# A change to a kernel

A Trainium2 kernel in Tile for eight cores. Each change is traced through the code before it is run; then its result is given, and at the end why.

## The inputs

From the reference program:

~~~python
D_MODEL = 1024
BATCH = 1
SEQ = 1024
DEPTH = 1
CHUNK = 64
Q_BLOCK = 128
PLE_DIM = 256
DEEPNORM_ALPHA = (2 * DEPTH) ** 0.25
DEEPNORM_BETA = (8 * DEPTH) ** -0.25
LN_EPS = 1e-5
RMS_EPS = 1e-6
MIX_WIDTH = D_MODEL
HEAD_DIM = 64
POOL_WIDTH = MIX_WIDTH // 4
POOL_GROUPS = 4
POOL_GROUP_DIM = POOL_WIDTH // POOL_GROUPS
POOL_WINDOWS = (2, 4, 8, 16)
SSD_WIDTH = 3 * MIX_WIDTH // 8
SSD_HEADS = SSD_WIDTH // HEAD_DIM
SSD_GROUPS = 2
SSD_STATE = 128
SSD_CONV = 4
SSD_XBC_WIDTH = SSD_WIDTH + 2 * SSD_GROUPS * SSD_STATE
SB_WIDTH = MIX_WIDTH - POOL_WIDTH - SSD_WIDTH
SB_HEADS = SB_WIDTH // HEAD_DIM
COL_POOL = 0
COL_Z = COL_POOL + POOL_WIDTH
COL_XBC = COL_Z + SSD_WIDTH
COL_DT = COL_XBC + SSD_XBC_WIDTH
COL_Q = COL_DT + SSD_HEADS
COL_K = COL_Q + SB_WIDTH
COL_V = COL_K + SB_WIDTH
IN_COLS = COL_V + SB_WIDTH
D_FF = ((8 * D_MODEL // 3 + 255) // 256) * 256
FFN_CONV = 3
kernel_name = 'hybrid_pool_ssd_stickbreak_deepnorm_trunk'
~~~

The reference program's inputs, by name, type and shape, before any split over the cores:

~~~text
x: bfloat16 [1, 1024, 1024]
p: bfloat16 [1, 1, 1024, 256]
w_in: bfloat16 [1, 1024, 2694]
pool_w: bfloat16 [1, 4, 64, 64]
pool_scale: bfloat16 [1, 256]
ssd_conv_w: bfloat16 [1, 4, 896]
ssd_conv_b: bfloat16 [1, 896]
ssd_dt_bias: bfloat16 [1, 6]
ssd_a_log: bfloat16 [1, 6]
ssd_d: bfloat16 [1, 6]
ssd_norm_w: bfloat16 [1, 384]
w_out: bfloat16 [1, 1024, 1024]
ln1_g: bfloat16 [1, 1024]
ln1_b: bfloat16 [1, 1024]
ffn_w_up: bfloat16 [1, 1024, 5632]
ffn_conv_w: bfloat16 [1, 3, 5632]
ffn_conv_b: bfloat16 [1, 5632]
ffn_w_down: bfloat16 [1, 2816, 1024]
ln2_g: bfloat16 [1, 1024]
ln2_b: bfloat16 [1, 1024]
ple_w_gate: bfloat16 [1, 1024, 1024]
ple_w_proj: bfloat16 [1, 256, 1024]
~~~

## The kernel

This version passes the check below.

~~~python
from contextlib import ExitStack
import concourse.bass as bass
import concourse.tile as tile
from concourse import mybir
from concourse.libnrt import CoreAddress, get_dma_mask_from_physical, logical_to_physical_core_id
BF = mybir.dt.bfloat16
F32 = mybir.dt.float32
ACT = mybir.ActivationFunctionType
OP = mybir.AluOpType
GROUPS = [list(range(8))]
ALPHA = 2.0 ** 0.25
NEG = -1.0e30
DEP = mybir.DependencyInfo(mybir.DependencyClass.Sync, mybir.DependencyReason.DATA)
_DUMP = ()
def input_shard_spec():
    return {}
def kernel(tc, ins, outs):
    nc = tc.nc
    es = ExitStack()
    ds = bass.ds
    pid_s = nc.sync.partition_id()
    pid_v = nc.vector.partition_id()
    pid_a = nc.scalar.partition_id()
    cst = es.enter_context(tc.sbuf_pool(name="cst", bufs=1))
    wts = es.enter_context(tc.sbuf_pool(name="wts", bufs=1))
    dmp = [0]
    def dump(name, ap, parts=128):
        if name not in _DUMP:
            return
        n = 1
        for d in ap.shape[1:]:
            n *= d
        t = cst.tile([128, 1024], BF, name="dump")
        nc.vector.memset(t[:], 0.0)
        dst = t[0:parts, 0:n]
        names = "abcd"[: len(ap.shape) - 1]
        if len(names) > 1:
            kw = {c: ap.shape[i + 1] for i, c in enumerate(names)}
            dst = dst.rearrange("p (%s) -> p %s" % (" ".join(names), " ".join(names)), **kw)
        nc.vector.tensor_copy(dst, ap)
        nc.sync.dma_start(out=outs[0][0, dmp[0] * 128:(dmp[0] + 1) * 128, :], in_=t[:])
        dmp[0] += 1
    def exchange(out_ap, in_ap, repeat=None, rearrange=None, stream=None):
        with tc.collective(replica_groups=GROUPS, shared_outs=[out_ap], sems=1, stream=stream) as cc:
            inc = cc.remote_dma_broadcast_einops(
                out_ap, in_ap, remote_sem=cc.sems[0], repeat=repeat, rearrange=rearrange)
            cc.wait_inc(cc.sems[0], inc, acquire=[out_ap])
    def after(inst, *earlier):
        for e in earlier:
            tc.add_manual_dep(inst.ins, e.ins.name, DEP, reason="load order")
    pre = []
    def load(out, in_, *gates, depth=4):
        d = nc.sync.dma_start(out=out, in_=in_)
        after(d, *gates)
        if len(pre) >= depth:
            after(d, pre[-depth])
        pre.append(d)
        return d
    x = ins["x"][0]
    win = ins["w_in"][0].rearrange("(k p) c -> p k c", p=128)
    xkv = cst.tile([128, 1024], BF, name="xkv")
    xtok = cst.tile([128, 1024], BF, name="xtok")
    xhal = cst.tile([32, 1024], BF, name="xhal")
    ms = ExitStack()
    ET = mybir.EngineType
    ms.enter_context(tc.manual_schedule(engines={ET.PE, ET.Activation, ET.DVE, ET.Pool, ET.SP}))
    mx = ExitStack()
    mxp = mx.enter_context(tc.sbuf_pool(name="mxp", bufs=1))
    wi = ExitStack()
    wip = wi.enter_context(tc.sbuf_pool(name="wip", bufs=1, side="right"))
    wxa = wip.tile([128, 8, 512], BF, name="wxa")
    wxb = wip.tile([128, 8, 384], BF, name="wxb")
    wdt = wip.tile([128, 8, 6], BF, name="wdt")
    wk = wip.tile([128, 8, 384], BF, name="wk")
    wv = wip.tile([128, 8, 384], BF, name="wv")
    wq = wip.tile([128, 8, 384], BF, name="wq")
    wp = wip.tile([128, 8, 256], BF, name="wp")
    dg = wip.tile([128, 28, 128], BF, name="dg", tag="dgz")
    prmc = cst.tile([28, 128], BF, name="prmc")
    prm = cst.tile([21, 128], BF, name="prm")
    cbr = mxp.tile([128, 896], BF, name="cbr")
    nc.vector.memset(cbr[:], 0.0)
    hp = cst.tile([128, 3, 6], BF, name="hp")
    pwb = cst.tile([128, 2, 128], BF, name="pwb")
    rows = lambda h: h[:].flatten().rearrange("(t p) -> t p", p=128)
    mhalf = cst.tile([128, 2], F32, name="mhalf")
    nc.vector.memset(mhalf[:], -0.5)
    warm = cst.tile([128, 2], F32, name="warm")
    nc.scalar.activation(warm[:], mhalf[:], ACT.Softplus)
    nc.scalar.dma_start(out=xhal[0:16, :], in_=x[ds((pid_a * 64 + 1008) % 1024, 16), :])
    nc.scalar.dma_start(out=xhal[16:32, :], in_=x[ds(pid_a * 64 + 496, 16), :])
    nc.scalar.dma_start(out=prmc[:], in_=rows(ins["ssd_conv_w"]))
    for i, n in enumerate(("ssd_dt_bias", "ssd_a_log")):
        nc.scalar.dma_start(out=hp[:, i, :], in_=ins[n][0].partition_broadcast(128))
    nc.scalar.dma_start(out=cbr[0:1, :], in_=ins["ssd_conv_b"][0:1, :])
    nc.scalar.dma_start(out=wdt[:], in_=win[:, :, 1536:1542])
    nc.sync.dma_start(out=wxa[:, 0:4, :], in_=win[:, 0:4, 640:1152])
    nc.sync.dma_start(out=xtok[0:64, :], in_=x[ds(pid_s * 64, 64), :])
    nc.sync.dma_start(out=xtok[64:128, :], in_=x[ds(pid_s * 64 + 512, 64), :])
    nc.sync.dma_start(out=wxa[:, 4:8, :], in_=win[:, 4:8, 640:1152])
    nc.sync.dma_start(out=wxb[:], in_=win[:, :, 1152:1536])
    nc.sync.dma_start(out=xkv[:], in_=x[ds(pid_s * 128, 128), :])
    nc.sync.dma_start(out=wk[:], in_=win[:, :, 1926:2310])
    nc.sync.dma_start(out=wv[:], in_=win[:, :, 2310:2694])
    nc.sync.dma_start(out=wq[:], in_=win[:, :, 1542:1926])
    nc.sync.dma_start(out=wp[:], in_=win[:, :, 0:256])
    nc.sync.dma_start(out=hp[:, 2, :], in_=ins["ssd_d"][0].partition_broadcast(128))
    nc.sync.dma_start(out=prm[0:2, :], in_=rows(ins["pool_scale"]))
    nc.sync.dma_start(out=prm[2:5, :], in_=rows(ins["ssd_norm_w"]))
    nc.sync.dma_start(out=prm[5:13, :], in_=rows(ins["ln1_g"]))
    nc.sync.dma_start(out=prm[13:21, :], in_=rows(ins["ln1_b"]))
    wrm = mxp.tile([128, 512], BF, name="wrm")
    nc.vector.memset(wrm[:], 0.0)
    ident = cst.tile([128, 128], BF, name="ident")
    nc.gpsimd.memset(ident[:], 1.0)
    nc.gpsimd.affine_select(out=ident[:], in_=ident[:], compare_op=OP.is_equal, fill=0.0,
                            base=0, pattern=[[-1, 128]], channel_multiplier=1)
    nones = cst.tile([128, 128], BF, name="nones")
    nc.vector.memset(nones[:], -1.0)
    ones = cst.tile([128, 128], F32, name="ones")
    nc.vector.memset(ones[:], 1.0)
    ahi = 1.1875
    al = cst.tile([128, 2, 128], BF, name="al")
    for i, v in enumerate((ahi, ALPHA - ahi)):
        nc.gpsimd.tensor_scalar(al[:, i, :], ident[:], v, None, OP.mult)
    idh = cst.tile([128, 128], BF, name="idh")
    nc.gpsimd.tensor_scalar(idh[:], ident[:], 0.5, None, OP.mult)
    hrow = cst.tile([128, 128], BF, name="hrow")
    nc.vector.memset(hrow[:], 0.5)
    blk = cst.tile([128, 2], F32, name="blk")
    nc.vector.memset(blk[:], 0.0)
    nc.vector.memset(blk[0:64, 0:1], 1.0)
    nc.vector.memset(blk[64:128, 1:2], 1.0)
    nzt = cst.tile([128, 8], F32, name="nzt")
    nc.vector.memset(nzt[:], 1.0)
    nc.vector.memset(nzt[:, 0:1], 0.0)
    nz = cst.tile([128, 1], F32, name="nz")
    nc.vector.tensor_copy(nz[:], nzt[:, ds(pid_v, 1)])
    iz = cst.tile([128, 1], F32, name="iz")
    nc.vector.tensor_scalar(iz[:], nz[:], -1.0, 1.0, OP.mult, OP.add)
    qz = mxp.tile([128, 3, 2, 128], BF, name="qz")
    nc.vector.memset(qz[0:64, :, 1, :], 0.0)
    nc.vector.memset(qz[64:128, :, 0, :], 0.0)
    hsend = mxp.tile([128, 8, 2, 48], BF, name="hsend")
    nc.vector.memset(hsend[:, 0, 0, :], 0.0)
    acc3 = mxp.tile([128, 768], BF, name="acc3")
    accv = acc3[:].rearrange("p (h c) -> p h c", c=128)
    nc.vector.memset(accv[:, :, 0:64], 0.0)
    m1 = cst.tile([128, 128], F32, name="m1")
    nc.gpsimd.affine_select(out=m1[:], in_=ones[:], compare_op=OP.is_gt, fill=0.0,
                            base=0, pattern=[[-1, 128]], channel_multiplier=1)
    nc.gpsimd.memset(m1[64:128, 0:64], 0.0)
    m2 = cst.tile([128, 128], F32, name="m2")
    nc.gpsimd.affine_select(out=m2[:], in_=ones[:], compare_op=OP.is_ge, fill=0.0,
                            base=0, pattern=[[1, 128]], channel_multiplier=-1)
    nc.gpsimd.memset(m2[0:64, 64:128], 0.0)
    ngm = cst.tile([128, 128], BF, name="ngm")
    nc.gpsimd.memset(ngm[:], 0.0)
    nc.gpsimd.affine_select(out=ngm[:], in_=ngm[:], compare_op=OP.is_ge, fill=NEG,
                            base=0, pattern=[[1, 128]], channel_multiplier=-1)
    nc.gpsimd.memset(ngm[0:64, 64:128], NEG)
    wtab = cst.tile([128, 896], BF, name="wtab")
    nc.gpsimd.memset(wtab[:], 0.0)
    nc.gpsimd.affine_select(out=wtab[:], in_=wtab[:], compare_op=OP.is_gt, fill=NEG,
                            base=-384, pattern=[[1, 896]], channel_multiplier=-1)
    ntri = cst.tile([128, 128], BF, name="ntri")
    nc.gpsimd.memset(ntri[:], -1.0)
    nc.gpsimd.affine_select(out=ntri[:], in_=ntri[:], compare_op=OP.is_ge, fill=0.0,
                            base=0, pattern=[[-1, 128]], channel_multiplier=1)
    cnt = cst.tile([128, 2, 64], F32, name="cnt")
    nc.gpsimd.iota(cnt[:], pattern=[[0, 2], [1, 64]], base=1, channel_multiplier=0,
                   allow_small_or_imprecise_dtypes=True)
    nc.gpsimd.memset(pwb[:], 0.0)
    for g in range(4):
        o = 64 * (g % 2)
        nc.sync.dma_start(out=pwb[o:o + 64, g // 2, o:o + 64], in_=ins["pool_w"][0, g])
    psu = es.enter_context(tc.psum_pool(name="psu", bufs=2))
    psm = es.enter_context(tc.psum_pool(name="psm", bufs=3))
    pso = es.enter_context(tc.psum_pool(name="pso", bufs=1))
    def pt(shape, dt=F32, name="m"):
        return psm.tile(shape, dt, name=name, tag="m")
    def spin(n):
        w = psu.tile([128, 512], F32, name="spin", tag="u")
        for i in range(n):
            nc.tensor.matmul(w[:], lhsT=wrm[:, 0:128], rhs=wrm[:], start=True, stop=True)
    spin(8)
    xT = mxp.tile([128, 8, 2, 80], BF, name="xT")
    pab = [pt([128, 4, 2, 64], BF) for i in range(2)]
    for k in range(8):
        nc.tensor.transpose(pab[k // 4][:, k % 4, :, :].rearrange("p b t -> p (b t)"), xtok[:, k * 128:(k + 1) * 128], ident[:])
    p1 = pt([128, 8, 32], BF)
    for k in range(8):
        nc.tensor.transpose(p1[:, k, :], xhal[:, k * 128:(k + 1) * 128], ident[0:32, 0:32])
    xTm = mxp.tile([128, 8, 128], BF, name="xTm")
    for b in range(2):
        nc.vector.tensor_copy(xT[:, 0:4, b, 16:80], pab[0][:, :, b, :])
        nc.scalar.copy(xT[:, 4:8, b, 16:80], pab[1][:, :, b, :])
    nc.vector.tensor_scalar(xT[:, :, 0, 0:16], p1[:, :, 0:16], nz[:], None, OP.mult)
    nc.vector.tensor_copy(xT[:, :, 1, 0:16], p1[:, :, 16:32])
    nc.vector.tensor_copy(xTm[:].rearrange("p k (b t) -> p k b t", b=2), xT[:, :, :, 16:80])
    pcv = pt([128, 28], BF)
    nc.tensor.transpose(pcv[:], prmc[:], ident[0:28, 0:28])
    spin(3)
    pcc = cst.tile([128, 28], F32, name="pcc")
    nc.vector.tensor_copy(pcc[:], pcv[:])
    dg = wip.tile([128, 28, 128], BF, name="dg", tag="dgz")
    diag = lambda e, j, t: e.tensor_scalar(dg[:, j * 7 + t, :], ident[:], pcc[:, j * 7 + t:j * 7 + t + 1], 0.5, OP.mult, OP.mult)
    for t in range(5, 7):
        for j in range(4):
            diag(nc.gpsimd, j, t)
    for t in range(2):
        for j in range(4):
            diag(nc.vector, j, t)
    for t in range(2, 5):
        for j in range(4):
            diag(nc.vector, j, t)
    u = mxp.tile([128, 7, 2, 67], BF, name="u")
    for t0, eng in ((0, nc.scalar.copy), (3, nc.vector.tensor_copy), (6, nc.scalar.copy)):
        nt = min(3, 7 - t0)
        pxb = pt([128, 3, 2, 67])
        for i in range(nt):
            t = t0 + i
            wx = wxa[:, :, t * 128:(t + 1) * 128] if t < 4 else wxb[:, :, t * 128 - 512:t * 128 - 384]
            for k in range(8):
                nc.tensor.matmul(pxb[:, i, :, :], lhsT=wx[:, k, :], rhs=xT[:, k, :, 13:80],
                                 start=k == 0, stop=k == 7)
        eng(u[:, t0:t0 + nt, :, :], pxb[:, 0:nt, :, :])
    xkT = mxp.tile([128, 8, 128], BF, name="xkT")
    pxk = [psu.tile([128, 4, 128], BF, name="pxk", tag="u") for i in range(2)]
    for k in range(8):
        nc.tensor.transpose(pxk[k // 4][:, k % 4, :], xkv[:, k * 128:(k + 1) * 128], ident[:])
    nc.vector.tensor_copy(xkT[:, 0:4, :], pxk[0][:])
    nc.scalar.copy(xkT[:, 4:8, :], pxk[1][:])
    pdt = pt([128, 6])
    for k in range(8):
        nc.tensor.matmul(pdt[:], lhsT=xTm[:, k, :], rhs=wdt[:, k, :], start=k == 0, stop=k == 7)
    dtr = mxp.tile([128, 6], F32, name="dtr")
    nc.vector.tensor_add(dtr[:], pdt[:], hp[:, 0, :])
    dt = mxp.tile([128, 6], F32, name="dt")
    nc.scalar.activation(dt[:], dtr[:], ACT.Softplus)
    ea_log = mxp.tile([128, 6], F32, name="ea_log")
    nc.scalar.activation(ea_log[:], hp[:, 1, :], ACT.Exp)
    adt = mxp.tile([128, 6], F32, name="adt")
    nc.vector.scalar_tensor_tensor(adt[:], dt[:], -1.0, ea_log[:], OP.mult, OP.mult)
    adt2 = mxp.tile([128, 2, 6], F32, name="adt2")
    for b in range(2):
        nc.vector.tensor_scalar(adt2[:, b, :], adt[:], blk[:, b:b + 1], None, OP.mult)
    adtM = mxp.tile([128, 6, 128], F32, name="adtM", tag="adtM")
    nc.gpsimd.tensor_tensor(adtM[:], m2[:].unsqueeze(1).to_broadcast([128, 6, 128]),
                            adt[:].unsqueeze(2).to_broadcast([128, 6, 128]), OP.mult)
    kvE = mxp.tile([128, 8, 768], BF, name="kvE")
    srecv = mxp.tile([128, 8, 108], F32, name="srecv")
    hprev = mxp.tile([128, 8, 2, 48], BF, name="hprev")
    ce = ExitStack()
    cc = ce.enter_context(tc.collective(replica_groups=GROUPS, shared_outs=[kvE[:], srecv[:], hprev[:]], sems=3))
    def send(i, out_ap, in_ap, **kw):
        inc = cc.remote_dma_broadcast_einops(out_ap, in_ap, remote_sem=cc.sems[i], **kw)
        cc.wait_inc(cc.sems[i], inc, acquire=[out_ap])
    kvs = mxp.tile([128, 768], BF, name="kvs")
    pk = pt([128, 3, 128])
    for m in range(3):
        for k in range(8):
            nc.tensor.matmul(pk[:, m, :], lhsT=wk[:, k, m * 128:(m + 1) * 128], rhs=xkT[:, k, :],
                             start=k == 0, stop=k == 7)
    nc.vector.tensor_copy(kvs[:, 0:384].rearrange("p (m q) -> p m q", m=3), pk[:])
    cmask = cst.tile([128, 4, 64], BF, name="cmask")
    for j in range(4):
        nc.vector.tensor_copy(cmask[:, j, :], wtab[:, ds(pid_v * 64 + (384 - 128 * j), 64)])
    inv = cst.tile([128, 2, 2, 64], F32, name="inv")
    for t in range(2):
        for hf in range(2):
            w = float((2, 4, 8, 16)[2 * t + hf])
            s = slice(64 * hf, 64 * hf + 64)
            nc.vector.tensor_scalar_min(cnt[s, t, :], cnt[s, t, :], w)
            nc.vector.memset(inv[s, t, :, :], 1.0 / w)
    icnt = cst.tile([128, 2, 64], F32, name="icnt")
    nc.vector.reciprocal(icnt[:], cnt[:])
    nc.vector.tensor_sub(icnt[:], icnt[:], inv[:, :, 0, :])
    nc.vector.scalar_tensor_tensor(inv[:, :, 0, :], icnt[:], iz[:], inv[:, :, 0, :], OP.mult, OP.add)
    pv = pt([128, 384])
    for k in range(8):
        nc.tensor.matmul(pv[:], lhsT=xkT[:, k, :], rhs=wv[:, k, :], start=k == 0, stop=k == 7)
    nc.scalar.copy(kvs[:, 384:768], pv[:])
    send(0, kvE[:], kvs[:], repeat="R p f -> S p R f")
    kst = cc.last_trigger
    pdd = pt([128, 4, 6])
    nc.tensor.matmul(pdd[:, 0, :], lhsT=m1[:], rhs=adt[:], start=True, stop=True)
    nc.tensor.matmul(pdd[:, 1, :], lhsT=m2[:], rhs=adt[:], start=True, stop=True)
    nc.tensor.matmul(pdd[:, 2:4, :], lhsT=ones[:], rhs=adt2[:], start=True, stop=True)
    dec = mxp.tile([128, 4, 6], F32, name="dec")
    nc.scalar.activation(dec[:], pdd[:], ACT.Exp)
    tot = dec[:, 2:4, :]
    E6 = mxp.tile([128, 6, 128], BF, name="E6")
    G6 = mxp.tile([128, 6, 128], BF, name="G6")
    def block_decays(g):
        pde = psu.tile([128, 3, 128], F32, name="pde", tag="u")
        nc.tensor.matmul(pde[:], lhsT=m1[:], rhs=adtM[:, 3 * g:3 * g + 3, :], start=True, stop=False)
        nc.tensor.matmul(pde[:], lhsT=ident[:], rhs=ngm[:].unsqueeze(1).to_broadcast([128, 3, 128]),
                         start=False, stop=True)
        nc.scalar.activation(E6[:, 3 * g:3 * g + 3, :], pde[:], ACT.Exp)
    th = mxp.tile([128, 7, 128], F32, name="th", tag="th")
    xa = mxp.tile([128, 7, 128], BF, name="xa")
    fl = lambda a: a.rearrange("p t c -> p (t c)")
    pcs = []
    for t0, t1 in ((0, 4), (4, 7)):
        pc_ = psu.tile([128, 4, 128], F32, name="pconv", tag="u")
        for t in range(t0, t1):
            for j in range(4):
                nc.tensor.matmul(pc_[:, t - t0, :], lhsT=dg[:, j * 7 + t, :], rhs=u[:, t, :, j:j + 64],
                                 start=j == 0, stop=False)
            nc.tensor.matmul(pc_[:, t - t0, :], lhsT=cbr[:, t * 128:(t + 1) * 128], rhs=hrow[:], start=False, stop=True)
        nc.scalar.activation(th[:, t0:t1, :], pc_[:, 0:t1 - t0, :], ACT.Tanh)
        nc.vector.scalar_tensor_tensor(fl(xa[:, t0:t1, :]), fl(th[:, t0:t1, :]), 1.0, fl(pc_[:, 0:t1 - t0, :]),
                                       OP.add, OP.mult)
    dump("xa", xa[:])
    block_decays(0)
    pq = pt([128, 3, 128])
    for m in range(3):
        for k in range(8):
            nc.tensor.matmul(pq[:, m, :], lhsT=wq[:, k, m * 128:(m + 1) * 128], rhs=xTm[:, k, :],
                             start=k == 0, stop=k == 7)
    ptr = pt([128, 5, 128], BF)
    for t in (0, 1, 2, 3, 4):
        nc.tensor.transpose(ptr[:, t, :], xa[:, t, :], ident[:])
    pcb = pt([128, 2, 128])
    for g in range(2):
        nc.tensor.matmul(pcb[:, g, :], lhsT=xa[:, 3 + g, :], rhs=xa[:, 5 + g, :], start=True, stop=True)
    nc.scalar.mul(qz[0:64, :, 0, :], pq[0:64, :, :], 0.125)
    nc.scalar.mul(qz[64:128, :, 1, :], pq[64:128, :, :], 0.125)
    bch = lambda a: a.unsqueeze(2).to_broadcast([128, 6, 64])
    xst = mxp.tile([128, 6, 64], BF, name="xst")
    nc.vector.tensor_copy(xst[:].rearrange("p h c -> p (h c)"), ptr[:, 0:3, :].rearrange("p t c -> p (t c)"))
    btok = mxp.tile([128, 2, 128], BF, name="btok")
    nc.scalar.copy(btok[:], ptr[:, 3:5, :])
    block_decays(1)
    gp = nc.gpsimd
    u0 = mxp.tile([128, 2, 2, 80], F32, name="u0")
    pu = psu.tile([128, 2, 160], F32, name="pu", tag="u")
    for t in range(2):
        for k in range(8):
            nc.tensor.matmul(pu[:, t, :], lhsT=wp[:, k, t * 128:(t + 1) * 128],
                             rhs=xT[:, k, :, :].rearrange("p b t -> p (b t)"), start=k == 0, stop=k == 7)
    xdt = mxp.tile([128, 6, 64], BF, name="xdt")
    nc.vector.tensor_tensor(xdt[:], xst[:], bch(dt[:]), OP.mult)
    xdd = mxp.tile([128, 6, 64], BF, name="xdd")
    nc.vector.tensor_tensor(xdd[:], xdt[:], bch(dec[:, 0, :]), OP.mult)
    nc.scalar.copy(u0[:], pu[:].rearrange("p t (b c) -> p t b c", b=2))
    ssend = mxp.tile([128, 8, 108], F32, name="ssend")
    nc.gpsimd.tensor_copy(ssend[:, :, 96:108],
                          tot.rearrange("p b h -> p (b h)").unsqueeze(1).to_broadcast([128, 8, 12]))
    xsD = mxp.tile([128, 6, 64], BF, name="xsD")
    def block_states():
        for b in range(2):
            pst = pt([128, 384])
            for g in range(2):
                nc.tensor.matmul(pst[:, g * 192:(g + 1) * 192], lhsT=btok[b * 64:b * 64 + 64, g, :],
                                 rhs=xdd[b * 64:b * 64 + 64, 3 * g:3 * g + 3, :].rearrange("p h c -> p (h c)"),
                                 start=True, stop=True)
            nc.vector.tensor_copy(
                ssend[:, :, b * 48:b * 48 + 48].rearrange("p s (h c) -> p s h c", h=6),
                pst[:].rearrange("p (h s c) -> p s h c", h=6, s=8))
        send(1, srecv[:], ssend[:], rearrange="R p S f -> S p R f")
        for g in range(2):
            nc.vector.tensor_tensor(G6[:, 3 * g:3 * g + 3, :], pcb[:, g, :].unsqueeze(1).to_broadcast([128, 3, 128]),
                                    E6[:, 3 * g:3 * g + 3, :], OP.mult)
        return cc.last_trigger
    sst = block_states()
    nc.gpsimd.tensor_tensor(xsD[:], xst[:], bch(hp[:, 2, :]), OP.mult)
    wz = wip.tile([128, 8, 384], BF, name="wz", tag="dgz")
    load(wz[:, 0:4, :], win[:, 0:4, 256:640], sst)
    load(wz[:, 4:8, :], win[:, 4:8, 256:640], sst)
    wo = wts.tile([128, 8, 1024], BF, name="wo")
    wosrc = ins["w_out"][0].rearrange("(k p) c -> p k c", p=128)
    for i in range(8):
        load(wo[:, i, :], wosrc[:, i, :], *((sst,) if i < 3 else ()))
    wpj = wts.tile([128, 2, 1024], BF, name="wpj")
    for k in range(2):
        load(wpj[:, k, :], ins["ple_w_proj"][0, k * 128:k * 128 + 128, :])
    ptok = cst.tile([128, 256], BF, name="ptok")
    load(ptok[0:64, :], ins["p"][0, 0][ds(pid_s * 64, 64), :])
    load(ptok[64:128, :], ins["p"][0, 0][ds(pid_s * 64 + 512, 64), :])
    wg = wts.tile([128, 8, 1024], BF, name="wg")
    gsrc = ins["ple_w_gate"][0].rearrange("(k p) c -> p k c", p=128)
    for i in range(8):
        load(wg[:, i, :], gsrc[:, i, :])
    fprm = cst.tile([8, 352], BF, name="fprm")
    load(
        fprm[0:6, :],
        ins["ffn_conv_w"][0].rearrange("j (g c) -> (j g) c", g=2)[:, ds(pid_s * 352, 352)])
    load(
        fprm[6:8, :],
        ins["ffn_conv_b"][:].rearrange("a (g c) -> (a g) c", g=2)[:, ds(pid_s * 352, 352)])
    wup = wts.tile([128, 8, 2, 352], BF, name="wup")
    upsrc = ins["ffn_w_up"][0].rearrange("(k p) (g c) -> p k g c", p=128, g=2)
    for k in range(0, 8, 2):
        for g in range(2):
            load(wup[:, k:k + 2, g, :], upsrc[:, k:k + 2, g, ds(pid_s * 352, 352)])
    units = [(7, 6), (5, 4), (3,), (2,), (1,), (0,)]
    def scores(ps, u):
        if len(u) == 2:
            for s, kb in enumerate(u):
                for t in range(3):
                    c = s * 384 + t * 128
                    nc.tensor.matmul(ps[:, c:c + 128], lhsT=kvE[:, kb, t * 128:(t + 1) * 128],
                                     rhs=qz[:, t, :, 64:128], start=c in (0, 512), stop=False, skip_group_check=True)
                for a, b in (((0, 6),), ((0, 2), (2, 6)))[s]:
                    c = s * 384
                    nc.tensor.matmul(ps[:, c + a * 64:c + b * 64], lhsT=ident[:],
                                     rhs=cmask[:, kb - 4, :].unsqueeze(1).to_broadcast([128, b - a, 64]),
                                     start=False, stop=True, skip_group_check=True)
        else:
            kb = u[0]
            for t in range(3):
                nc.tensor.matmul(ps[:, t * 256:t * 256 + 256], lhsT=kvE[:, kb, t * 128:(t + 1) * 128],
                                 rhs=qz[:, t, :, :], start=t in (0, 2), stop=False, skip_group_check=True)
            psv = ps[:].rearrange("p (h c) -> p h c", c=128)
            for a, b in ((0, 4), (4, 6)):
                nc.tensor.matmul(psv[:, a:b, 0:64], lhsT=ident[:],
                                 rhs=cmask[:, kb, :].unsqueeze(1).to_broadcast([128, b - a, 64]),
                                 start=False, stop=True, skip_group_check=True)
    s2 = mxp.tile([128, 2, 2, 80], F32, name="s2")
    s4 = mxp.tile([128, 2, 2, 80], F32, name="s4")
    s8 = mxp.tile([128, 2, 80], F32, name="s8")
    s16 = mxp.tile([128, 2, 80], F32, name="s16")
    pw = mxp.tile([128, 2, 2, 64], F32, name="pw")
    pd = mxp.tile([128, 2, 2, 64], BF, name="pd")
    for t in range(2):
        gp.tensor_tensor(s2[:, t, :, 1:80], u0[:, t, :, 1:80], u0[:, t, :, 0:79], OP.add)
        gp.tensor_tensor(s4[:, t, :, 3:80], s2[:, t, :, 3:80], s2[:, t, :, 1:78], OP.add)
    H = lambda L, s: L[:, s * 384:(s + 1) * 384]
    Ls = []
    kept = {}
    accs = [acc3]
    zt = mxp.tile([128, 384], F32, name="zt")
    zg = mxp.tile([128, 384], F32, name="zg")
    pz = pu = None
    for i, un in enumerate(units):
        ps = psu.tile([128, 768], F32, name="ps", tag="u")
        scores(ps, un)
        kept[i] = ps
        L = mxp.tile([128, 768], BF, name="L%d" % i)
        nc.scalar.activation(L[:], ps[:], ACT.Softplus)
        Ls.append(L)
        if i == 1:
            a5 = mxp.tile([128, 384], BF, name="a5")
            nc.vector.tensor_add(a5[:], H(Ls[0], 0), H(Ls[0], 1))
            a4 = mxp.tile([128, 384], BF, name="a4")
            nc.vector.tensor_add(a4[:], a5[:], H(Ls[1], 0))
            nc.vector.tensor_tensor(accv[:, :, 64:128], a4[:].rearrange("p (h c) -> p h c", c=64),
                                    H(Ls[1], 1).rearrange("p (h c) -> p h c", c=64), OP.add)
            sdec = mxp.tile([128, 6, 8, 16], F32, name="sdec", tag="th")
            ssta = mxp.tile([128, 6, 8, 16], F32, name="ssta", tag="adtM")
            sout = mxp.tile([128, 6, 8, 16], F32, name="sout")
            for b in range(2):
                gp.tensor_copy(
                    sdec[:, :, :, b * 8:b * 8 + 8],
                    srecv[:, :, 96 + b * 6:102 + b * 6].rearrange("p r h -> p h r").unsqueeze(2)
                    .to_broadcast([128, 6, 8, 8]))
                nc.vector.tensor_copy(
                    ssta[:, :, :, b * 8:b * 8 + 8].rearrange("p h c r -> p (h c) r"),
                    srecv[:, :, b * 48:b * 48 + 48].rearrange("p r x -> p x r"))
            gp.memset(sdec[:, :, :, 0:1], 0.0)
            gp.tensor_tensor(s8[:, :, 7:80], s4[:, 1, :, 7:80], s4[:, 1, :, 3:76], OP.add)
            gp.tensor_tensor(s16[64:128, :, 15:80], s8[64:128, :, 15:80], s8[64:128, :, 7:72], OP.add)
            for t, hf, src in ((0, 0, s2[:, 0]), (0, 1, s4[:, 0]), (1, 0, s8[:]), (1, 1, s16[:])):
                s = slice(64 * hf, 64 * hf + 64)
                gp.tensor_tensor(pw[s, t], src[s, :, 16:80], inv[s, t], OP.mult)
            for t in range(2):
                gp.tensor_tensor(pd[:, t], pw[:, t], u0[:, t, :, 16:80], OP.subtract)
        if 2 <= i < 5:
            nacc = mxp.tile([128, 768], BF, name="acc%d" % (4 - i))
            nc.vector.tensor_add(nacc[:], accs[-1][:], L[:])
            accs.append(nacc)
        if i == 4:
            flat = lambda a: a[:].rearrange("p h c r -> p (h c r)")
            nc.vector.tensor_tensor_scan(flat(sout), flat(sdec), flat(ssta), 0.0, OP.mult, OP.add)
            sov = sout[:].rearrange("p h c r -> p r (h c)")
            nc.vector.tensor_copy(hsend[:, 1:8, 0, :], sov[:, 0:7, :])
            gp.tensor_copy(hsend[:, 0:8, 1, :], sov[:, 7:15, :])
            send(2, hprev[:], hsend[:], rearrange="R p S b f -> S p R b f")
            ce.close()
    wpool = mx.enter_context(tc.sbuf_pool(name="wpool", bufs=2))
    po = pso.tile([128, 3, 128], F32, name="po")
    def seg(ps, a, b, lhsT, rhs_of):
        c = a
        while c < b:
            e = min(b, (c // 512 + 1) * 512)
            nc.tensor.matmul(ps[:, c:e], lhsT=lhsT, rhs=rhs_of(c, e), start=False, stop=True, skip_group_check=True)
            c = e
    def weights(i):
        un, L = units[i], Ls[i]
        if i >= 4:
            ps = kept[i]
        else:
            ps = psu.tile([128, 768], F32, name="ps", tag="u")
            scores(ps, un)
        seg(ps, 0, 768, ntri[:], lambda c, e: L[:, c:e])
        if i == 0:
            seg(ps, 384, 768, nones[:], lambda c, e: L[:, c - 384:e - 384])
        elif i == 1:
            seg(ps, 0, 384, nones[:], lambda c, e: a5[:, c:e])
            seg(ps, 384, 768, nones[:], lambda c, e: a4[:, c - 384:e - 384])
        else:
            seg(ps, 0, 768, nones[:], lambda c, e: accs[i - 2][:, c:e])
        W = wpool.tile([128, 768], BF, name="W")
        nc.scalar.activation(W[:], ps[:], ACT.Exp)
        return W
    def values(i, W, first, last):
        un = units[i]
        for h in range(6):
            o = 64 * (h % 2)
            vl = lambda kb: kvE[:, kb, 384 + h * 64:384 + h * 64 + 64]
            def mm(c0, c1, kb, rhs):
                nc.tensor.matmul(po[o:o + 64, h // 2, c0:c1], lhsT=vl(kb), rhs=rhs,
                                 start=first and h < 2, stop=last, skip_group_check=True)
            if len(un) == 2:
                for s, kb in enumerate(un):
                    mm(64, 128, kb, W[:, s * 384 + h * 64:s * 384 + h * 64 + 64])
            else:
                mm(0, 128, un[0], W[:, h * 128:h * 128 + 128])
    mixT = cst.tile([128, 8, 128], BF, name="mixT")
    y1 = mxp.tile([128, 6, 64], F32, name="y1")
    hg = mxp.tile([128, 384], F32, name="hg")
    sq = mxp.tile([128, 384], F32, name="sq")
    ss = mxp.tile([128, 2], F32, name="ss")
    hgn = mxp.tile([128, 384], BF, name="hgn")
    Wt = {}
    order = [4, 5, 0, 1, 2, 3]
    for n, i in enumerate(order):
        Wt[i] = weights(i)
        if n == 0:
                pprm = pt([128, 21], BF)
                nc.tensor.transpose(pprm[:], prm[:], ident[0:21, 0:21])
                pc = cst.tile([128, 21], F32, name="pc")
                nc.vector.tensor_copy(pc[:], pprm[:])
        if n == 1:
            pyd = pt([128, 6, 64])
            for h in range(6):
                nc.tensor.matmul(pyd[:, h, :], lhsT=G6[:, h, :], rhs=xdt[:, h, :], start=h == 0, stop=False, skip_group_check=True)
            nc.tensor.matmul(pyd[:].rearrange("p h c -> p (h c)"), lhsT=ident[:], rhs=xsD[:].rearrange("p h c -> p (h c)"),
                             start=False, stop=True, skip_group_check=True)
        if n == 2:
            pz = pt([128, 384])
            for k in range(8):
                nc.tensor.matmul(pz[:], lhsT=xTm[:, k, :], rhs=wz[:, k, :], start=k == 0, stop=k == 7)
            nc.scalar.activation(zt[:], pz[:], ACT.Tanh, scale=0.5)
            nc.vector.scalar_tensor_tensor(zg[:], zt[:], 1.0, pz[:], OP.add, OP.mult)
        if n == 3:
            pyo = pt([128, 6, 64])
            hpv = hprev[:].rearrange("p r b (h c) -> p b h r c", h=6)
            for b in range(2):
                for h in range(6):
                    nc.tensor.matmul(pyo[b * 64:b * 64 + 64, h, :], lhsT=xa[:, 5 + h // 3, b * 64:b * 64 + 64],
                                     rhs=hpv[:, b, h, :, :], start=True, stop=True, skip_group_check=True)
            nc.vector.tensor_tensor(y1[:], pyo[:], bch(dec[:, 1, :]), OP.mult)
            nc.vector.tensor_tensor(y1[:], y1[:], pyd[:], OP.add)
            dump("y1", y1[:])
            nc.vector.scalar_tensor_tensor(hg[:], y1[:].rearrange("p h c -> p (h c)"), 0.5, zg[:], OP.mult, OP.mult)
            for g in range(2):
                nc.scalar.activation(sq[:, g * 192:(g + 1) * 192], hg[:, g * 192:(g + 1) * 192], ACT.Square,
                                     accum_out=ss[:, g:g + 1])
            nc.vector.tensor_scalar(ss[:], ss[:], 1.0 / 192.0, 1e-6, OP.mult, OP.add)
            gp.tensor_tensor(ss[:], ss[:], mhalf[:], OP.pow)
            for g in range(2):
                nc.vector.tensor_scalar(hgn[:, g * 192:(g + 1) * 192], hg[:, g * 192:(g + 1) * 192], ss[:, g:g + 1],
                                        None, OP.mult)
        if n == 4:
            pmx = pt([128, 2, 128])
            for t in range(2):
                nc.tensor.matmul(pmx[:, t, :], lhsT=pwb[:, t, :], rhs=pd[:, t, :, :].rearrange("p b c -> p (b c)"),
                                 start=True, stop=True)
            for t in range(2):
                nc.vector.tensor_scalar(mixT[:, t, :], pmx[:, t, :], pc[:, t:t + 1], None, OP.mult)
        if n == 5:
            pth = pt([128, 3, 128], BF)
            for t in range(3):
                nc.tensor.transpose(pth[:, t, :], hgn[:, t * 128:(t + 1) * 128], ident[:])
            for t in range(3):
                nc.vector.tensor_scalar(mixT[:, 2 + t, :], pth[:, t, :], pc[:, 2 + t:3 + t], None, OP.mult)
        if n >= 1:
            values(order[n - 1], Wt[order[n - 1]], n == 1, False)
    wi.close()
    ltp = es.enter_context(tc.sbuf_pool(name="ltp", bufs=1, side="right", reuse_waits="tile"))
    bc = ltp.tile([128, 2, 1024], BF, name="bc")
    st = cst.tile([128, 2, 6], F32, name="st")
    pwo = [pt([128, 512]) for n in range(2)]
    for n in range(2):
        for i in range(2):
            nc.tensor.matmul(pwo[n][:], lhsT=al[:, i, :], rhs=xtok[:, n * 512:(n + 1) * 512], start=i == 0, stop=False)
    for k in range(5):
        for n in range(2):
            nc.tensor.matmul(pwo[n][:], lhsT=mixT[:, k, :], rhs=wo[:, k, n * 512:(n + 1) * 512], start=False, stop=False)
    values(3, Wt[3], False, True)
    nc.vector.tensor_copy(mixT[:, 5:8, :], po[:])
    dump("mixT", mixT[:])
    for n in range(2):
        for k in range(5, 8):
            nc.tensor.matmul(pwo[n][:], lhsT=mixT[:, k, :], rhs=wo[:, k, n * 512:(n + 1) * 512], start=False, stop=k == 7)
        nc.vector.bn_stats(st[:, n, :], pwo[n][:])
    def ln_scale(st):
        mv = cst.tile([128, 2], F32, name="mv")
        nc.vector.bn_aggr(mv[:], st[:].rearrange("p a b -> p (a b)"))
        rs = cst.tile([128, 1], F32, name="rs")
        nc.vector.tensor_scalar(rs[:], mv[:, 1:2], 1e-5, None, OP.add)
        nc.gpsimd.tensor_tensor(rs[:], rs[:], mhalf[:, 0:1], OP.pow)
        return mv, rs
    p1 = pt([128, 3, 8], BF)
    for t in range(3):
        n = 128 if t < 2 else 96
        nc.tensor.transpose(p1[0:n, t, :], fprm[:, t * 128:t * 128 + n], ident[0:8, 0:8])
    fc = cst.tile([128, 3, 8], F32, name="fc")
    nc.vector.tensor_copy(fc[:, 0:2, :], p1[:, 0:2, :])
    nc.vector.tensor_copy(fc[0:96, 2, :], p1[0:96, 2, :])
    spin(4)
    pT = cst.tile([128, 2, 128], BF, name="pT")
    pp = pt([128, 2, 128], BF)
    for k in range(2):
        nc.tensor.transpose(pp[:, k, :], ptok[:, k * 128:(k + 1) * 128], ident[:])
    nc.scalar.copy(pT[:], pp[:])
    mv, rs = ln_scale(st)
    xh = cst.tile([128, 1024], BF, name="xh")
    x1s = cst.tile([128, 8, 128], BF, name="x1s")
    nmr = cst.tile([128, 1], F32, name="nmr")
    nc.vector.scalar_tensor_tensor(nmr[:], mv[:, 0:1], -1.0, rs[:], OP.mult, OP.mult)
    nc.vector.tensor_scalar(xh[:, 0:512], pwo[0][:], mv[:, 0:1], rs[:], OP.subtract, OP.mult)
    nc.scalar.activation(xh[:, 512:1024], pwo[1][:], ACT.Identity, bias=nmr[:], scale=rs[:])
    for n in range(2):
        for hf in range(2):
            pxh = psu.tile([128, 2, 128], BF, name="pxh", tag="u")
            ks = [4 * n + 2 * hf + i for i in range(2)]
            for i, k in enumerate(ks):
                nc.tensor.transpose(pxh[:, i, :], xh[:, k * 128:(k + 1) * 128], ident[:])
            for i, k in enumerate(ks):
                o, src = x1s[:, k, :], pxh[:, i, :]
                if hf:
                    nc.scalar.activation(o, src, ACT.Identity, bias=pc[:, 13 + k:14 + k], scale=pc[:, 5 + k:6 + k])
                else:
                    nc.vector.tensor_scalar(o, src, pc[:, 5 + k:6 + k], pc[:, 13 + k:14 + k], OP.mult, OP.add)
    dump("x1s", x1s[:])
    ms.close()
    mx.close()
    ms = ExitStack()
    ms.enter_context(tc.manual_schedule(engines={ET.PE, ET.Activation, ET.DVE, ET.Pool}))
    fx = es.enter_context(tc.sbuf_pool(name="fx", bufs=1))
    wdn = [ltp.tile([128, 8, 1024], BF, name="wdn%d" % t) for t in range(2)]
    dsrc = ins["ffn_w_down"][0].rearrange("(r q) c -> r q c", r=8)
    def load_dn(tl, t, *gate):
        n = 128 if t < 2 else 96
        for r in range(0, 8, 2):
            load(tl[0:n, r:r + 2, :], dsrc[r:r + 2, t * 128:t * 128 + n, :].rearrange("r q c -> q r c"),
                 *gate)
    wdn.append(fx.tile([128, 8, 1024], BF, name="wdn2"))
    x1E = fx.tile([128, 2, 8, 4, 128], BF, name="x1E", tag="big")
    with tc.collective(replica_groups=GROUPS, shared_outs=[x1E[:]], sems=2, stream="x1") as cc:
        for b in range(2):
            dst = x1E[:, b].rearrange("p r k c -> p r (k c)")
            inc = cc.remote_dma_broadcast_einops(
                dst, x1s[:, 4 * b:4 * b + 4, :].rearrange("p k c -> p (k c)"), remote_sem=cc.sems[b],
                repeat="R p f -> S p R f")
            cc.wait_inc(cc.sems[b], inc, acquire=[dst])
    x1T = lambda k: x1s[:, k, :]
    sg = fx.tile([128, 1024], F32, name="sg")
    pgt = [pt([128, 512]) for n in range(2)]
    for h in range(2):
        for n in range(2):
            for k in range(4 * h, 4 * h + 4):
                nc.tensor.matmul(pgt[n][:], lhsT=x1T(k), rhs=wg[:, k, n * 512:(n + 1) * 512],
                                 start=k == 0, stop=k == 7)
    for n in range(2):
        nc.scalar.activation(sg[:, n * 512:(n + 1) * 512], pgt[n][:], ACT.Tanh, scale=0.5)
    ppj = psu.tile([128, 1024], F32, name="pf", tag="u")
    for n in range(2):
        for k in range(2):
            nc.tensor.matmul(ppj[:, n * 512:(n + 1) * 512], lhsT=pT[:, k, :], rhs=wpj[:, k, n * 512:(n + 1) * 512],
                             start=k == 0, stop=k == 1)
    ple = fx.tile([128, 1024], BF, name="ple")
    nc.vector.scalar_tensor_tensor(ple[:], sg[:], 1.0, ppj[:], OP.add, OP.mult)
    pdn = [pt([128, 512]) for n in range(2)]
    for k in range(8):
        for i in range(2):
            nc.tensor.matmul(pdn[k // 4][:, (k % 4) * 128:(k % 4 + 1) * 128], lhsT=x1T(k), rhs=al[:, i, :],
                             start=k % 4 == 0 and i == 0, stop=False, skip_group_check=True)
    cbuf = es.enter_context(tc.sbuf_pool(name="cbuf", bufs=2))
    ffr = []
    for t in range(3):
        n = 128 if t < 2 else 96
        cs = []
        for g in range(2):
            pf = psu.tile([128, 1024], F32, name="pf", tag="u")
            for b in range(2):
                for k in range(8):
                    mm = nc.tensor.matmul(pf[0:n, b * 512:(b + 1) * 512], lhsT=wup[:, k, g, t * 128:t * 128 + n],
                                          rhs=x1E[:, k // 4, :, k % 4, b * 64:(b + 1) * 64], start=k == 0, stop=k == 7)
                    if t == 0 and g == 0 and b == 0 and k == 7:
                        for i in range(3):
                            load_dn(wdn[i], i, mm)
                        for i, nm in enumerate(("ln2_g", "ln2_b")):
                            load(bc[:, i, :], ins[nm][0].partition_broadcast(128))
            c = cbuf.tile([128, 1024], F32, name="c%d" % g)
            nc.scalar.activation(c[0:n, :], pf[0:n, :], ACT.Identity, bias=fc[0:n, t, 6 + g:7 + g],
                                 scale=fc[0:n, t, 4 + g:5 + g])
            nc.vector.scalar_tensor_tensor(c[0:n, 1:1024], pf[0:n, 0:1023], fc[0:n, t, 2 + g:3 + g], c[0:n, 1:1024],
                                           OP.mult, OP.add)
            nc.vector.scalar_tensor_tensor(c[0:n, 2:1024], pf[0:n, 0:1022], fc[0:n, t, g:g + 1], c[0:n, 2:1024],
                                           OP.mult, OP.add)
            cs.append(c)
        sl = cbuf.tile([128, 1024], F32, name="sl")
        nc.scalar.activation(sl[0:n, :], cs[0][0:n, :], ACT.Silu)
        asd = fx.tile([128, 8, 2, 64], BF, name="asd%d" % t)
        nc.vector.tensor_tensor(asd[0:n].rearrange("p s b c -> p b s c"),
                                sl[0:n, :].rearrange("p (b s c) -> p b s c", b=2, s=8),
                                cs[1][0:n, :].rearrange("p (b s c) -> p b s c", b=2, s=8), OP.mult)
        fr = fx.tile([128, 8, 128], BF, name="ffr%d" % t)
        exchange(fr[0:n], asd[0:n].rearrange("p s b c -> p s (b c)"), rearrange="R p S f -> S p R f",
                 stream="a%d" % t)
        ffr.append(fr)
    for n in range(2):
        nc.tensor.matmul(pdn[n][:], lhsT=idh[:], rhs=ple[:, n * 512:(n + 1) * 512],
                         start=False, stop=False, skip_group_check=True)
    for t in range(3):
        n = 128 if t < 2 else 96
        for hf in range(2):
            for r in range(8):
                nc.tensor.matmul(pdn[hf][:], lhsT=ffr[t][0:n, r, :],
                                 rhs=wdn[t][0:n, r, hf * 512:(hf + 1) * 512],
                                 start=False, stop=t == 2 and r == 7, skip_group_check=True)
    st2 = cst.tile([128, 2, 6], F32, name="st2")
    for n in range(2):
        nc.vector.bn_stats(st2[:, n, :], pdn[n][:])
    mv, rs = ln_scale(st2)
    nmr = cst.tile([128, 1], F32, name="nmr2")
    cuts = ((0, 256), (256, 512), (512, 1024))
    fin = [fx.tile([128, b - a], BF, name="fin%d" % n) for n, (a, b) in enumerate(cuts)]
    xo = [fx.tile([128, b - a], BF, name="xo%d" % n) for n, (a, b) in enumerate(cuts)]
    for n, (a, b) in enumerate(cuts):
        if n < 2:
            nc.vector.tensor_scalar(xo[n][:], pdn[0][:, a:b], mv[:, 0:1], rs[:], OP.subtract, OP.mult)
        else:
            nc.scalar.activation(xo[n][:], pdn[1][:], ACT.Identity, bias=nmr[:], scale=rs[:])
        nc.vector.tensor_mul(fin[n][:], xo[n][:], bc[:, 0, a:b])
        nc.vector.tensor_add(fin[n][:], fin[n][:], bc[:, 1, a:b])
        if n == 0:
            nc.vector.scalar_tensor_tensor(nmr[:], mv[:, 0:1], -1.0, rs[:], OP.mult, OP.mult)
    finE = [fx.tile([128, 8, b - a], BF, name="finE%d" % n) for n, (a, b) in enumerate(cuts)]
    def store(n, r, src):
        for b in range(2):
            dst = outs[0][0, b * 512:(b + 1) * 512, cuts[n][0]:cuts[n][1]].rearrange("(r i) c -> i r c", r=8)
            nc.sync.dma_start(out=dst[:, r, :], in_=src[b * 64:b * 64 + 64])
    ms.close()
    with tc.collective(replica_groups=GROUPS, shared_outs=[f[:] for f in finE], sems=3, stream="out") as cc:
        for arm in tc.SwitchCoreId([mybir.EngineType.Pool, mybir.EngineType.SP], n=128):
            rank = arm.logical % 8
            base = arm.logical - rank
            root = logical_to_physical_core_id(base, arm.node_id_4)
            to = CoreAddress.from_physical(root)
            mask = lambda c: get_dma_mask_from_physical(logical_to_physical_core_id(c, arm.node_id_4), root)
            if rank:
                for n in range(3):
                    cc.remote_dma(finE[n][:, rank, :], fin[n][:], remote_sem=cc.sems[n], pid=to.pnc,
                                  routing_id=to.rid, dma_engine_mask=mask(arm.logical))
            else:
                cc.wait_entry_barrier(synchronizes=[f[:] for f in finE])
                total = sum(bin(mask(base + r)).count("1") for r in range(1, 8))
                for n in range(3):
                    cc.wait_inc(cc.sems[n], total, acquire=[finE[n][:]])
                with tc.manual_schedule(engines={ET.SP}):
                    store(0, 0, fin[0][:])
                    store(1, 0, fin[1][:])
                    store(0, slice(1, 8), finE[0][:, 1:8, :])
                    store(2, 0, fin[2][:])
                    store(1, slice(1, 8), finE[1][:, 1:8, :])
                    store(2, slice(1, 8), finE[2][:, 1:8, :])
    es.close()
~~~

## The check

Each version is built for the chip and then run in the instruction-level simulator with its race detector on. The run must end, and the outputs must be finite and agree with the reference within bounds. A version can fail by a data race, a semaphore race, a deadlock, NaN or inf, wrong values, a read of memory that it has not written, or a refusal by the build. The simulator fills memory that was never written with NaN and refuses most reads of bytes that still belong to an earlier tile. Tile gives a tile its slot at its first write; tiles of one tag take their slots in the order in which the code first writes them, while other ready work may be reordered; a deadlock over slots is found when the kernel is built. The race detector takes semaphore waits and drains, with what follows from them, as order. Queue order serves between TensorE's matmuls and transposes, except in the row-tile case below; on another engine it does not order a compute instruction's write after an earlier compute instruction's read, whatever the distance. It also counts as data races, when nothing orders them, two engines on one PSUM bank and 32-partition quadrant, reads included; two matmuls from different row tiles of one tiling mode into one bank and quadrant; and two Pool instructions in which different Q7 cores both read or both write the same 16 partitions, the cores being counted from each operand's start partition. A wait on an engine's compute instruction covers its earlier compute instructions. Most reads of SBUF or PSUM bytes last written under another tensor's name are refused, padding included.

## Change 1, to the kernel above

~~~diff
--- before.py
+++ after.py
@@ -480,7 +480,7 @@
             send(2, hprev[:], hsend[:], rearrange="R p S b f -> S p R b f")
             ce.close()
     wpool = mx.enter_context(tc.sbuf_pool(name="wpool", bufs=2))
-    po = pso.tile([128, 3, 128], F32, name="po")
+    po = pso.tile([128, 3, 128], F32, name="po", tag="po")
     def seg(ps, a, b, lhsT, rhs_of):
         c = a
         while c < b:
@@ -592,6 +592,18 @@
             nc.tensor.matmul(pwo[n][:], lhsT=mixT[:, k, :], rhs=wo[:, k, n * 512:(n + 1) * 512], start=False, stop=False)
     values(3, Wt[3], False, True)
     nc.vector.tensor_copy(mixT[:, 5:8, :], po[:])
+    p1 = pt([128, 3, 8], BF)
+    for t in range(3):
+        n = 128 if t < 2 else 96
+        nc.tensor.transpose(p1[0:n, t, :], fprm[:, t * 128:t * 128 + n], ident[0:8, 0:8])
+    fc = cst.tile([128, 3, 8], F32, name="fc")
+    nc.vector.tensor_copy(fc[:, 0:2, :], p1[:, 0:2, :])
+    nc.vector.tensor_copy(fc[0:96, 2, :], p1[0:96, 2, :])
+    pT = cst.tile([128, 2, 128], BF, name="pT")
+    pp = psu.tile([128, 2, 128], BF, name="pp", tag="u")
+    for k in range(2):
+        nc.tensor.transpose(pp[:, k, :], ptok[:, k * 128:(k + 1) * 128], ident[:])
+    nc.scalar.copy(pT[:], pp[:])
     dump("mixT", mixT[:])
     for n in range(2):
         for k in range(5, 8):
@@ -601,22 +613,14 @@
         mv = cst.tile([128, 2], F32, name="mv")
         nc.vector.bn_aggr(mv[:], st[:].rearrange("p a b -> p (a b)"))
         rs = cst.tile([128, 1], F32, name="rs")
-        nc.vector.tensor_scalar(rs[:], mv[:, 1:2], 1e-5, None, OP.add)
-        nc.gpsimd.tensor_tensor(rs[:], rs[:], mhalf[:, 0:1], OP.pow)
+        nc.gpsimd.tensor_scalar(rs[:], mv[:, 1:2], 1e-5, -0.5, OP.add, OP.pow)
         return mv, rs
-    p1 = pt([128, 3, 8], BF)
-    for t in range(3):
-        n = 128 if t < 2 else 96
-        nc.tensor.transpose(p1[0:n, t, :], fprm[:, t * 128:t * 128 + n], ident[0:8, 0:8])
-    fc = cst.tile([128, 3, 8], F32, name="fc")
-    nc.vector.tensor_copy(fc[:, 0:2, :], p1[:, 0:2, :])
-    nc.vector.tensor_copy(fc[0:96, 2, :], p1[0:96, 2, :])
+    ppj = psu.tile([128, 1024], F32, name="pf", tag="u")
+    for n in range(2):
+        for k in range(2):
+            nc.tensor.matmul(ppj[:, n * 512:(n + 1) * 512], lhsT=pT[:, k, :], rhs=wpj[:, k, n * 512:(n + 1) * 512],
+                             start=k == 0, stop=k == 1)
     spin(4)
-    pT = cst.tile([128, 2, 128], BF, name="pT")
-    pp = pt([128, 2, 128], BF)
-    for k in range(2):
-        nc.tensor.transpose(pp[:, k, :], ptok[:, k * 128:(k + 1) * 128], ident[:])
-    nc.scalar.copy(pT[:], pp[:])
     mv, rs = ln_scale(st)
     xh = cst.tile([128, 1024], BF, name="xh")
     x1s = cst.tile([128, 8, 128], BF, name="x1s")
@@ -626,7 +630,8 @@
     nc.scalar.activation(xh[:, 512:1024], pwo[1][:], ACT.Identity, bias=nmr[:], scale=rs[:])
     for n in range(2):
         for hf in range(2):
-            pxh = psu.tile([128, 2, 128], BF, name="pxh", tag="u")
+            pool, tag = ((psm, "m"), (pso, "po"), (psu, "u"), (psm, "m"))[2 * n + hf]
+            pxh = pool.tile([128, 2, 128], BF, name="pxh", tag=tag)
             ks = [4 * n + 2 * hf + i for i in range(2)]
             for i, k in enumerate(ks):
                 nc.tensor.transpose(pxh[:, i, :], xh[:, k * 128:(k + 1) * 128], ident[:])
@@ -636,7 +641,8 @@
                     nc.scalar.activation(o, src, ACT.Identity, bias=pc[:, 13 + k:14 + k], scale=pc[:, 5 + k:6 + k])
                 else:
                     nc.vector.tensor_scalar(o, src, pc[:, 5 + k:6 + k], pc[:, 13 + k:14 + k], OP.mult, OP.add)
-    dump("x1s", x1s[:])
+    pj = cst.tile([128, 1024], BF, name="pj")
+    nc.scalar.copy(pj[:], ppj[:])
     ms.close()
     mx.close()
     ms = ExitStack()
@@ -668,13 +674,8 @@
                                  start=k == 0, stop=k == 7)
     for n in range(2):
         nc.scalar.activation(sg[:, n * 512:(n + 1) * 512], pgt[n][:], ACT.Tanh, scale=0.5)
-    ppj = psu.tile([128, 1024], F32, name="pf", tag="u")
-    for n in range(2):
-        for k in range(2):
-            nc.tensor.matmul(ppj[:, n * 512:(n + 1) * 512], lhsT=pT[:, k, :], rhs=wpj[:, k, n * 512:(n + 1) * 512],
-                             start=k == 0, stop=k == 1)
     ple = fx.tile([128, 1024], BF, name="ple")
-    nc.vector.scalar_tensor_tensor(ple[:], sg[:], 1.0, ppj[:], OP.add, OP.mult)
+    nc.vector.scalar_tensor_tensor(ple[:], sg[:], 1.0, pj[:], OP.add, OP.mult)
     pdn = [pt([128, 512]) for n in range(2)]
     for k in range(8):
         for i in range(2):
@@ -682,20 +683,32 @@
                              start=k % 4 == 0 and i == 0, stop=False, skip_group_check=True)
     cbuf = es.enter_context(tc.sbuf_pool(name="cbuf", bufs=2))
     ffr = []
+    mms = []
+    def up(pf, g, t, n, ks):
+        for b in range(2):
+            for k in ks:
+                mms.append(nc.tensor.matmul(
+                    pf[0:n, b * 512:(b + 1) * 512], lhsT=wup[:, k, g, t * 128:t * 128 + n],
+                    rhs=x1E[:, k // 4, :, k % 4, b * 64:(b + 1) * 64], start=k == 0, stop=k == 7))
     for t in range(3):
         n = 128 if t < 2 else 96
         cs = []
         for g in range(2):
-            pf = psu.tile([128, 1024], F32, name="pf", tag="u")
-            for b in range(2):
-                for k in range(8):
-                    mm = nc.tensor.matmul(pf[0:n, b * 512:(b + 1) * 512], lhsT=wup[:, k, g, t * 128:t * 128 + n],
-                                          rhs=x1E[:, k // 4, :, k % 4, b * 64:(b + 1) * 64], start=k == 0, stop=k == 7)
-                    if t == 0 and g == 0 and b == 0 and k == 7:
-                        for i in range(3):
-                            load_dn(wdn[i], i, mm)
-                        for i, nm in enumerate(("ln2_g", "ln2_b")):
-                            load(bc[:, i, :], ins[nm][0].partition_broadcast(128))
+            if t == 0:
+                if g == 0:
+                    pf0 = [psu.tile([128, 1024], F32, name="pf", tag="u") for i in range(2)]
+                    for i in range(2):
+                        up(pf0[i], i, 0, 128, range(4))
+                up(pf0[g], g, 0, 128, range(4, 8))
+                pf = pf0[g]
+                if g == 0:
+                    for i in range(3):
+                        load_dn(wdn[i], i, mms[-1])
+                    for i, nm in enumerate(("ln2_g", "ln2_b")):
+                        load(bc[:, i, :], ins[nm][0].partition_broadcast(128))
+            else:
+                pf = psu.tile([128, 1024], F32, name="pf", tag="u")
+                up(pf, g, t, n, range(8))
             c = cbuf.tile([128, 1024], F32, name="c%d" % g)
             nc.scalar.activation(c[0:n, :], pf[0:n, :], ACT.Identity, bias=fc[0:n, t, 6 + g:7 + g],
                                  scale=fc[0:n, t, 4 + g:5 + g])
~~~

### Trace

1. Hunks in order.
- `po` gains `tag="po"` in `pso`.
- The `p1`/`fc` and `pp`/`pT` blocks move ahead of the last `pwo` matmuls. `pp` leaves `psm` tag m for `psu` tag u.
- `ln_scale` drops the DVE add and the Pool `tensor_tensor` pow for one Pool `tensor_scalar`.
- The `ppj` matmuls move before `spin(4)`.
- The four `pxh` tiles go to psm/m, pso/po, psu/u, psm/m.
- New `pj` (`cst`, bf16, 2048 B) is copied from `ppj` on ScalarE, and `ple` reads `pj`. The dump of x1s goes.
- For t=0 the up projection takes k 0..3 for both g, then k 4..7. The `load_dn` gate becomes `mms[-1]`.

2. PSUM space. `psu` has 2 slots of 4096 B, so 4 banks. `psm` has 3 banks and `pso` has 1, giving 8. `pxh` is 512 B and `pp` is 512 B, so neither enlarges a slot. The sum stays at 8 banks.

3. SBUF space, since `pj` adds 2048 B.
- `cst` sums to 23808 B before and 25856 B after.
- `wts` is 16384+4096+16384+11264 = 48128.
- Phase one: `mxp` with 32 B padding comes to about 87200 and `wpool` to 3072. `wip` is 8192+6144+96+3*6144+4096+7168 = 44128. The total is 25856+48128+87200+3072+44128 = 208384.
- The limit of 224 KiB less 16 KiB of scratch is about 208 KiB, which leaves about 4,400 B.
- Phase two: `fx` is 71680 (wdn2 and x1E 32768, sg 4096, ple 2048, asd and ffr 12288, fin and xo 4096, finE 16384). `cbuf` is 24576 and `ltp` 36864. With `cst` and `wts` the total is 207104.

Both phases fit.

4. psm slots around the output projection. First writes in order are pth, pwo[0], pwo[1], p1, pxh#0, pxh#3. By the time of p1, the readers of pmx, pyo, pyd and pth (all DVE) stand earlier in the DVE order, so p1 gets the third slot. Could pxh#0 wait on something behind it? It needs p1 released by the two `fc` copies, which stand on DVE right after `tensor_copy(mixT[:, 5:8, :], po[:])`. Their inputs are p1 transposes placed on PE after `values(3, ...)`. pxh#3 needs pxh#0 or a `pwo` slot. `pwo[0]` is last read by the `xh[:, 0:512]` operation, `pwo[1]` by the ScalarE one, and pxh#0 by DVE. All come earlier in program order, so there is no cycle.

5. psu slots. pp takes a slot left by a `ps` of `weights`, released by its Exp. ppj takes the other. Its matmuls need `pT`, written by `nc.scalar.copy(pT[:], pp[:])`, which depends only on pp. spin takes pp's slot after that copy. pxh#2 arrives while ppj is still live, because `nc.scalar.copy(pj[:], ppj[:])` comes after the pxh readers. spin has no reader, so its slot frees after its last matmul, and pxh#2 uses that one. Two slots suffice. Had spin needed ppj's slot there would be a loop, but pp's reader precedes spin.

6. pso. `po` is finished by `values(3, Wt[3], False, True)` and read by the mixT copy. pxh#1 shares tag "po" with bufs=1 and waits for that DVE read. Its own reader is ScalarE (hf=1), and nothing else takes the slot. No bank has two engines on it without an edge, since a slot handover carries the release wait.

7. Moved reads. p1 reads `fprm` and pp reads `ptok`; ppj reads `wpj`. These are loaded by SP before the units loop. Gates are `sst` for wz and wo[0..2] only, plus the fourth-previous load. Can one of those loads wait for PE work behind p1? wz shares tag dgz with `dg`, whose reads are the convolution matmuls, long before. The rest have fresh space in `wts` and `cst`. PE may stall longer for fprm, but it does not hang.

8. mixT and pwo. The pwo groups stay open while the p1 and pp transposes run. A bf16 transpose clears the written bits of its own bank, as the Trainium skill's PSUM page says. p1 is in the third psm bank and pp in a psu bank, so the open sums in pwo[0] and pwo[1] keep their bits.

9. `nc.gpsimd.tensor_scalar(rs[:], mv[:, 1:2], 1e-5, -0.5, OP.add, OP.pow)`. Both operands are fp32 in SBUF, [128,1], and start at partition 0. The value is (var+1e-5)^-0.5, equal to the old pair. Pow was already run on Pool as tensor_tensor, and immediate tensor_scalar was too. The Trainium skill does not say whether pow as second operation of a Pool tensor_scalar is allowed, so this is a small residual doubt. The old Pool instruction read rs written by DVE; the new one reads mv written by DVE, again across engines, so a semaphore is generated. rs is read by DVE and ScalarE.

10. The second `ln_scale` reuses `mv` and `rs` at bufs=1. Readers of the first pair are the Pool `tensor_scalar` that forms rs, nmr and xh, all far earlier, so those slots free.

11. `pj`. It is written in full, 1024 columns, before `ms.close()`, and `pj` lives in `cst`, so `mx.close()` leaves it. ppj covers two banks, n=0 and n=1, each started at k==0 and stopped at k==1. `ple` becomes (sg+1)*bf16(ppj). The extra rounding is about 2^-9 relative on a term that is then stored as bf16 anyway and halved by `idh`. That is small against a bf16 bound.

12. The t=0 up projection. The calls are up(pf0[0],0..3), up(pf0[1],0..3), then up(pf0[0],4..7), and at g=1 up(pf0[1],4..7). For pf0[0]: b=0 k=0 starts bank 0, k=1..3 add, and b=1 k=0 starts bank 1. pf0[1] does the same in the other two banks. Later k=4..7 with start False add onto set bits, and k==7 stops. Does any start intervene in these banks between? pgt and pdn are in psm, and pdn was issued earlier. No bits are cleared. n=128 is right for t=0 in both calls, and wup columns 0..127 are used for each g.

13. Slots for pf0. Both psu slots are needed at once. ppj is released by the pj copy and pxh#2 by its DVE readers, both in the earlier region. t=1, g=0 then waits for pf0[0]'s three readers (one ScalarE, two DVE), which are issued in t=0, g=0. They do not depend on t=1. ScalarE reads pf0[0] while PE writes pf0[1], in different banks.

14. x1E half 0 is read by k 0..3 and half 1 by k 4..7. Each half has its own `wait_inc(..., acquire=[dst])`, so both reads follow their arrival. Semaphores are unchanged.

15. The `mms[-1]` gate at t=0, g=0 is the b=1, k=7 matmul of pf0[0]. It depends on no wdn load, so the gate cannot close a loop. `load_dn` still runs once per tile and covers rows 0:n; ffr reads use the same n. The bc load is intact.

16. Weighing. No certain fault appears. The riskiest new access is pxh#2 in psu beside the live ppj. It is closed by spin having no reader and by pp's release through the pT copy. Minor doubts are the SBUF margin of about 4,400 B and pow in a Pool tensor_scalar. The forecast is a pass.

Verdict before the run: it passes the check (chance of passing: 86 in 100).

### Result

The version was refused by the build.

~~~text
AssertionError: tensor_scalar on nc.gpsimd: op0=add and op1=pow must each be one of bypass, add, subtract, mult, max, min, is_equal, is_gt, is_ge, is_le, is_lt, the Pool engine's TENSOR_SCALAR op set (neuron-cc: NCC_IXCG966 "Instruction engine check failed (Pool)"; a bit-vector op pair is a Vector-engine-only form there, NCC_IBIR766). not_equal and the bit-vector ops run on nc.vector.tensor_scalar; divide, pow, mod and abs_max on neither engine's tensor_scalar
~~~

## Trying a fix

Step 9 left this open as a residual doubt: `nc.gpsimd.tensor_scalar` in `ln_scale` has op0=add and op1=pow, and the message's list for that instruction lacks pow. Neither engine's tensor_scalar takes pow, so the pow has to leave the `tensor_scalar`; the try brings back the old pair, a DVE add and a Pool `tensor_tensor` pow with `mhalf`.

~~~diff
--- before.py
+++ after.py
@@ -614,5 +614,6 @@
         nc.vector.bn_aggr(mv[:], st[:].rearrange("p a b -> p (a b)"))
         rs = cst.tile([128, 1], F32, name="rs")
-        nc.gpsimd.tensor_scalar(rs[:], mv[:, 1:2], 1e-5, -0.5, OP.add, OP.pow)
+        nc.vector.tensor_scalar(rs[:], mv[:, 1:2], 1e-5, None, OP.add)
+        nc.gpsimd.tensor_tensor(rs[:], rs[:], mhalf[:, 0:1], OP.pow)
         return mv, rs
     ppj = psu.tile([128, 1024], F32, name="pf", tag="u")
~~~

The two lines are those of the passing kernel, and `mhalf` still stands in `cst`, so the refusal should go for both calls of `ln_scale`. No space is added. The build stopped early, so a later fault could still show: the SBUF total with `pj`, or the slots of tags u, m and po under the moved tiles. The orders of the slots look free of a loop, which weighs for a pass. Chance of passing: 81 in 100.

The patched version passed the check.

The run confirms that the restored pair builds and that the rest of the change passes with it, though no run tested those hunks one by one; the patched version was not run on a chip. The patch cures the fault, for the refused form is gone. It gives up the fusion in `ln_scale`, so the separate DVE add is back, and the hop from DVE to Pool goes through `rs` again instead of `mv`. The try names no other place, and the code shows none.

## Why change 1 failed

What decides is which operations one instruction takes on one engine: by the build's assertion, both operations of a Pool `tensor_scalar` have to be in that engine's set for it. Slots, semaphores and values play no part. Before the change the add ran on DVE, and the power was a Pool `tensor_tensor` whose exponent came from the memset tile `mhalf`, a form that the first kernel already built with.

On a chip. The build refuses this version, so no program exists and nothing reaches a chip.

The trace in hindsight. Step 9 went wrong. It quoted the deciding line, checked dtype, shape, start partition and value, and then treated the combination as a "small residual doubt". Acceptance of an operation in one instruction was noted beside acceptance of another instruction with other operations, and neither covers the pair. The printed code gave a warning: the first kernel's Pool `tensor_scalar` calls use only `OP.mult`, and its powers are Pool `tensor_tensor` calls against `mhalf`, though an immediate would have been shorter. That pattern pointed at a restriction; the exact set comes from the message.

Step 16 did count pow among the minor doubts, but ranked the `pxh` slot in `psu` as the riskiest access, above the one new instruction form. The patched version keeps that slot and passed.

Step 4's list of first writes in tag m is right to go from `p1` to pxh#0 and pxh#3, because `pp` is now in `psu`. Step 3's margin is about 4,400 B, as written, and the patched version built with `pj` in place.

To carry over. When a change writes a new `tensor_scalar`, gives one other operations or moves one to another engine, check both op0 and op1 against the operations allowed for that instruction on that engine; pow accepted in a Pool `tensor_tensor` says nothing about pow in a Pool `tensor_scalar`.
